# A change to a kernel

A Trainium2 kernel in Tile. Each change is traced through the code before it is run; then its result is given, and at the end why.

## The reference

~~~python
import jax, jax.numpy as jnp
from jax import lax
import numpy as np
D_MODEL = 1024
BATCH = 1
SEQ = 512
DEPTH = 2
D_MIX = D_MODEL
N_MIXERS = 4
D_GROUP = D_MIX // N_MIXERS
HEAD_DIM = 64
N_HEADS = D_GROUP // HEAD_DIM
CONF_KERNEL = 31
SHORT_KERNEL = 3
POOL_WINDOWS = (2, 4, 8, 16)
POOL_GROUP = D_GROUP // len(POOL_WINDOWS)
CHUNK = 128
D_FF = 2816
N_IN_PIECES = 8
D_IN = N_IN_PIECES * D_GROUP
FFN_RESIDUAL = 0.5
EPS = 1e-6
kernel_name = "hybrid_macaron_parallel_conv_pool_gmlp"
def rmsnorm(x, g):
    xf = x.astype(jnp.float32)
    y = xf * lax.rsqrt(jnp.mean(xf * xf, axis=-1, keepdims=True) + EPS)
    return (y * g.astype(jnp.float32)).astype(x.dtype)
def layernorm(x, g, b):
    xf = x.astype(jnp.float32)
    mu = jnp.mean(xf, axis=-1, keepdims=True)
    xc = xf - mu
    y = xc * lax.rsqrt(jnp.mean(xc * xc, axis=-1, keepdims=True) + EPS)
    return (y * g.astype(jnp.float32) + b.astype(jnp.float32)).astype(x.dtype)
def causal_depthwise_conv(x, w):
    k, c = w.shape
    return lax.conv_general_dilated(
        x, w[:, None, :].astype(x.dtype), window_strides=(1,), padding=[(k - 1, 0)],
        dimension_numbers=("NWC", "WIO", "NWC"), feature_group_count=c)
def swiglu(h, w1, w3, w2):
    return (jax.nn.silu(h @ w1) * (h @ w3)) @ w2
def conformer_conv(val, gate, conv_w, conv_b, ln_g, ln_b):
    y = val * jax.nn.sigmoid(gate)
    y = causal_depthwise_conv(y, conv_w) + conv_b
    return jax.nn.silu(layernorm(y, ln_g, ln_b))
def short_gated_conv(b_gate, c_gate, xv, conv_w):
    return b_gate * causal_depthwise_conv(c_gate * xv, conv_w)
def multiscale_pool(xp, pool_w, pool_scale):
    bsz, s, _ = xp.shape
    xf = xp.astype(jnp.float32)
    cs = jnp.cumsum(xf, axis=1)
    pos = jnp.arange(1, s + 1, dtype=jnp.float32)[:, None]
    outs = []
    for g, w in enumerate(POOL_WINDOWS):
        sl = slice(g * POOL_GROUP, (g + 1) * POOL_GROUP)
        c = cs[..., sl]
        lagged = jnp.pad(c, ((0, 0), (w, 0), (0, 0)))[:, :s]
        mean = (c - lagged) / jnp.minimum(pos, float(w))
        outs.append(mean - xf[..., sl])
    d = jnp.stack(outs, axis=2).astype(xp.dtype)
    y = jnp.einsum("bsgc,gcd->bsgd", d, pool_w).reshape(bsz, s, D_GROUP)
    return y * pool_scale
def chunked_spatial_gating(u, v, ln_g, ln_b, w_s, b_s):
    bsz, s, _ = v.shape
    v = layernorm(v, ln_g, ln_b)
    vc = v.reshape(bsz, s // CHUNK, CHUNK, N_HEADS, HEAD_DIM)
    mask = jnp.tril(jnp.ones((CHUNK, CHUNK), dtype=bool))
    ws = jnp.where(mask[None], w_s, 0.0).astype(v.dtype)
    mixed = jnp.einsum("hts,bnshc->bnthc", ws, vc) + b_s.T[None, None, :, :, None]
    return u * mixed.reshape(bsz, s, D_GROUP)
def setup_inputs(seed: int = 0) -> dict:
    key = jax.random.key(seed)
    ks = iter(jax.random.split(key, 32))
    def nrm(shape, scale):
        return jax.random.normal(next(ks), shape, dtype=jnp.float32) * scale
    def gain(shape):
        return 1.0 + nrm(shape, 0.02)
    L = DEPTH
    return {
        "x": nrm((BATCH, SEQ, D_MODEL), 1.0),
        "ffn1_norm": gain((L, D_MODEL)),
        "ffn1_w1": nrm((L, D_MODEL, D_FF), D_MODEL ** -0.5),
        "ffn1_w3": nrm((L, D_MODEL, D_FF), D_MODEL ** -0.5),
        "ffn1_w2": nrm((L, D_FF, D_MODEL), D_FF ** -0.5),
        "mix_norm": gain((L, D_MODEL)),
        "w_in": nrm((L, D_MODEL, D_IN), D_MODEL ** -0.5),
        "conf_conv_w": nrm((L, CONF_KERNEL, D_GROUP), CONF_KERNEL ** -0.5),
        "conf_conv_b": nrm((L, D_GROUP), 0.02),
        "conf_ln_g": gain((L, D_GROUP)),
        "conf_ln_b": nrm((L, D_GROUP), 0.02),
        "sconv_w": nrm((L, SHORT_KERNEL, D_GROUP), SHORT_KERNEL ** -0.5),
        "pool_w": nrm((L, len(POOL_WINDOWS), POOL_GROUP, POOL_GROUP), POOL_GROUP ** -0.5),
        "pool_scale": 1.0 + nrm((L, D_GROUP), 0.1),
        "gmlp_ln_g": gain((L, D_GROUP)),
        "gmlp_ln_b": nrm((L, D_GROUP), 0.02),
        "gmlp_w_s": nrm((L, N_HEADS, CHUNK, CHUNK), CHUNK ** -0.5),
        "gmlp_b_s": 1.0 + nrm((L, N_HEADS, CHUNK), 0.02),
        "w_out": nrm((L, D_MIX, D_MODEL), D_MIX ** -0.5),
        "ffn2_norm": gain((L, D_MODEL)),
        "ffn2_w1": nrm((L, D_MODEL, D_FF), D_MODEL ** -0.5),
        "ffn2_w3": nrm((L, D_MODEL, D_FF), D_MODEL ** -0.5),
        "ffn2_w2": nrm((L, D_FF, D_MODEL), D_FF ** -0.5),
        "final_norm": gain((D_MODEL,)),
    }
def reference(x, ffn1_norm, ffn1_w1, ffn1_w3, ffn1_w2, mix_norm, w_in,
              conf_conv_w, conf_conv_b, conf_ln_g, conf_ln_b, sconv_w,
              pool_w, pool_scale, gmlp_ln_g, gmlp_ln_b, gmlp_w_s, gmlp_b_s,
              w_out, ffn2_norm, ffn2_w1, ffn2_w3, ffn2_w2, final_norm):
    for l in range(DEPTH):
        h = rmsnorm(x, ffn1_norm[l])
        x = x + FFN_RESIDUAL * swiglu(h, ffn1_w1[l], ffn1_w3[l], ffn1_w2[l])
        h = rmsnorm(x, mix_norm[l])
        p = h @ w_in[l]
        a_val, a_gate, s_b, s_c, s_x, pool_in, g_u, g_v = jnp.split(p, N_IN_PIECES, axis=-1)
        y_a = conformer_conv(a_val, a_gate, conf_conv_w[l], conf_conv_b[l],
                             conf_ln_g[l], conf_ln_b[l])
        y_b = short_gated_conv(s_b, s_c, s_x, sconv_w[l])
        y_c = multiscale_pool(pool_in, pool_w[l], pool_scale[l])
        y_d = chunked_spatial_gating(g_u, g_v, gmlp_ln_g[l], gmlp_ln_b[l],
                                     gmlp_w_s[l], gmlp_b_s[l])
        mix = jnp.concatenate([y_a, y_b, y_c, y_d], axis=-1)
        x = x + mix @ w_out[l]
        h = rmsnorm(x, ffn2_norm[l])
        x = x + FFN_RESIDUAL * swiglu(h, ffn2_w1[l], ffn2_w3[l], ffn2_w2[l])
    return rmsnorm(x, final_norm)
_first_inputs = setup_inputs
def setup_inputs(seed=0):
    import zlib
    import numpy as np
    out = dict(_first_inputs(seed))
    spreads = {}
    factors = {'ffn1_norm': 4.308,
     'conf_conv_b': 4.563,
     'conf_ln_g': 7.921,
     'conf_ln_b': 8.0,
     'gmlp_ln_g': 8.0,
     'gmlp_ln_b': 8.0,
     'gmlp_b_s': 5.773,
     'ffn2_norm': 6.94,
     'final_norm': 2.905}
    for name, (base, spread) in spreads.items():
        noise = np.random.default_rng([zlib.crc32(name.encode()), seed]).standard_normal(out[name].shape)
        drawn = base * np.exp(spread * noise) if base else spread * noise
        out[name] = __import__('jax').numpy.asarray(drawn.astype(out[name].dtype))
    for name, factor in factors.items():
        out[name] = (out[name] * factor).astype(out[name].dtype)
    return out
_narrow_inputs = setup_inputs
def setup_inputs(seed=0):
    out = dict(_narrow_inputs(seed))
    wider = {'conf_ln_g': 5.04,
     'conf_ln_b': 4.92,
     'pool_scale': 6.75,
     'gmlp_ln_g': 5.46,
     'gmlp_ln_b': 5.35,
     'gmlp_b_s': 5.21,
     'final_norm': 3.28}
    for name, times in wider.items():
        mean = out[name].mean()
        out[name] = (mean + times * (out[name] - mean)).astype(out[name].dtype)
    return out
_drawn_inputs = setup_inputs
def setup_inputs(seed=0):
    import zlib
    import numpy as np
    out = dict(_drawn_inputs(seed))
    spreads = {}
    factors = {}
    for name, (base, spread) in spreads.items():
        noise = np.random.default_rng([zlib.crc32(name.encode()), seed]).standard_normal(out[name].shape)
        drawn = base * np.exp(spread * noise) if base else spread * noise
        out[name] = __import__('jax').numpy.asarray(drawn.astype(out[name].dtype))
    for name, factor in factors.items():
        out[name] = (out[name] * factor).astype(out[name].dtype)
    return out
~~~

## The kernel

This version passes the check below.

~~~python
from contextlib import ExitStack
import numpy as np
import concourse.bass as bass
import concourse.tile as tile
from concourse import mybir
from concourse._compat import with_exitstack
from concourse.masks import make_identity
F32 = mybir.dt.float32
F32R = mybir.dt.float32r
I32 = mybir.dt.int32
AF = mybir.ActivationFunctionType
ALU = mybir.AluOpType
P = 128
T = 512
D = 1024
KD = D // P
DFF = 2816
KF = DFF // P
DEPTH = 2
EPS = 1e-6
TAPS = 31
NB = T // P
C_N1, C_NM, C_N2 = 0, 8, 16
C_CW = 24
C_CB = C_CW + 2 * TAPS
C_CG = C_CB + 2
C_CBB = C_CG + 2
C_SW = C_CBB + 2
C_PS = C_SW + 6
C_LAYER = C_PS + 2
C_FN = DEPTH * C_LAYER
C_IW = C_FN + 8
C_R16 = C_IW + 2
C_ALL = C_R16 + 32
@with_exitstack
def trunk(ctx: ExitStack, tc: tile.TileContext, x, par, tab, w13, w2, wi, wg, wo, woa, out):
    nc = tc.nc
    V, S, G, PE = nc.vector, nc.scalar, nc.gpsimd, nc.tensor
    const = ctx.enter_context(tc.tile_pool(name="const", bufs=1))
    acts = ctx.enter_context(tc.tile_pool(name="acts", bufs=1))
    wts = ctx.enter_context(tc.tile_pool(name="wts", bufs=4))
    tmp = ctx.enter_context(tc.tile_pool(name="tmp", bufs=3))
    small = ctx.enter_context(tc.tile_pool(name="small", bufs=2))
    psm = ctx.enter_context(tc.tile_pool(name="psm", bufs=6, space=bass.MemoryType.PSUM))
    psx = ctx.enter_context(tc.tile_pool(name="psx", bufs=2, space=bass.MemoryType.PSUM))
    ones = const.tile([P, 4], F32, name="ones")
    V.memset(ones, 1.0)
    warm = const.tile([P, 4], F32, name="warm")
    S.activation(warm, ones, AF.Sigmoid)
    pt = const.tile([P, C_ALL], F32, name="pt")
    G.dma_start(pt, par)
    xt = [acts.tile([P, T], F32, name=f"x{k}", tag=f"x{k}") for k in range(KD)]
    first = [acts.tile([P, 2, 256], F32, name=f"wf{i}", tag=f"s{16 + i}h") for i in range(4)]
    for k in range(KD):
        nc.sync.dma_start(xt[k], x[k])
        if k % 2 == 0:
            c = slice(k * P, (k + 2) * P)
            nc.sync.dma_start(first[k // 2], w13[0, 0, :, :, c].rearrange("a p c -> p a c"))
    ident = const.tile([P, P], F32, name="ident")
    make_identity(nc, ident)
    mean_w = const.tile([P, P], F32, name="mean_w")
    V.memset(mean_w, 1.0 / 256.0)
    expo = const.tile([P, NB], F32, name="expo")
    V.memset(expo, -0.5)
    def load_w(src, ncol, name):
        raw = wts.tile([P, ncol], F32, tag="raw", name=f"raw_{name}")
        nc.sync.dma_start(raw, src)
        hi = wts.tile([P, ncol], F32R, tag="whi", name=f"whi_{name}")
        S.copy(hi, raw)
        lo = wts.tile([P, ncol], F32R, tag="wlo", name=f"wlo_{name}")
        V.tensor_tensor(lo, raw, hi.bitcast(F32), ALU.subtract)
        return hi, lo
    def mm3(ps, hi, lo, xh, xl, first, last):
        PE.matmul(ps, hi, xh, start=first, stop=False)
        PE.matmul(ps, hi, xl, start=False, stop=False)
        PE.matmul(ps, lo, xh, start=False, stop=last)
    def split(t, name, tag):
        hi = acts.tile([P, T], F32R, tag=f"{tag}h", name=f"{name}h")
        S.copy(hi, t)
        lo = acts.tile([P, T], F32R, tag=f"{tag}l", name=f"{name}l")
        V.tensor_tensor(lo, t, hi.bitcast(F32), ALU.subtract)
        return hi, lo
    def rsqrt(v, n, name):
        y = small.tile([P, n], F32, tag=f"ry{n}", name=f"ry_{name}")
        G.tensor_tensor(y, v, expo[:, 0:n], ALU.pow)
        return y
    def rstd_of(sqs, n, name, b0=0, nb=NB):
        ps = psx.tile([P, 512], F32, tag="aux", name=f"pst_{name}")
        for b in range(nb):
            for i, sq in enumerate(sqs):
                PE.matmul(
                    ps[:, b : b + 1], sq[:, (b0 + b) * P : (b0 + b + 1) * P], ones[:, 0:1],
                    start=(i == 0), stop=(i == len(sqs) - 1),
                )
        v = small.tile([P, nb], F32, tag=f"rv{nb}", name=f"rv_{name}")
        V.tensor_scalar(v, ps[:, 0:nb], 1.0 / n, EPS, ALU.mult, ALU.add)
        return rsqrt(v, nb, name)
    def spread(y, name, nb=NB):
        pr = psx.tile([P, T], F32, tag="aux", name=f"pr_{name}")
        for b in range(nb):
            PE.transpose(pr[:, b * P : (b + 1) * P], y[:, b : b + 1].broadcast_to([P, P]), ident)
        return pr
    def row(pr, name):
        r = small.tile([P, T], F32, tag="R", name=f"R_{name}", bufs=1)
        S.copy(r, pr)
        return r
    class Norm:
        def __init__(self, name, gcol):
            self.name, self.gcol, self.acc, self.h, self.l = name, gcol, None, [], []
        def gained(self, k):
            nm = f"{self.name}_{k}"
            g = pt[:, self.gcol + k : self.gcol + k + 1]
            hi = acts.tile([P, T], F32R, tag=f"gh{k}", name=f"gh_{nm}")
            S.activation(hi, xt[k], AF.Copy, scale=g)
            lo = acts.tile([P, T], F32R, tag=f"gl{k}", name=f"gl_{nm}")
            V.scalar_tensor_tensor(lo, xt[k], g, hi.bitcast(F32), ALU.mult, ALU.subtract)
            self.h.append(hi)
            self.l.append(lo)
        def square(self, k, c=slice(0, T)):
            sq = tmp.tile([P, T], F32, tag="sq", name=f"sq_{self.name}_{k}_{c.start}", bufs=2)
            S.activation(sq[:, c], xt[k][:, c], AF.Square)
            if self.acc is not None:
                V.tensor_tensor(sq[:, c], self.acc[:, c], sq[:, c], ALU.add)
            return sq
        def add(self, k):
            if self.gcol is not None:
                self.gained(k)
            self.acc = self.square(k)
        def stats(self):
            self.rc = rstd_of([self.acc], D, self.name)
        def finish(self):
            self.R = row(spread(self.rc, self.name), self.name)
    def ffn(f, nrm, nxt, name, start=False, end=False):
        ah, al = [], []
        held = []
        j0 = 1 if start else 0
        def up(j, p1, p3):
            h1 = tmp.tile([P, T], F32, tag="h1", name=f"h1_{name}{j}")
            V.tensor_tensor(h1, p1, nrm.R, ALU.mult)
            a = tmp.tile([P, T], F32, tag="a", name=f"a_{name}{j}")
            S.activation(a, h1, AF.Sigmoid)
            V.tensor_tensor(a, a, h1, ALU.mult)
            V.tensor_tensor(a, p3, a, ALU.mult)
            h, l = split(a, f"a_{name}{j}", f"s{j}")
            ah.append(h)
            al.append(l)
        for j in range(KF):
            p1 = psm.tile([P, T], F32, tag="mm", name=f"p1_{name}{j}")
            p3 = psm.tile([P, T], F32, tag="mm", name=f"p3_{name}{j}")
            if start and j == 0:
                ws = []
                for k in range(KD):
                    nrm.gained(k)
                    if k % 2 == 0:
                        i = k // 2
                        hi = acts.tile([P, 2, 256], F32R, name=f"wfh{i}", tag=f"s{16 + i}l")
                        S.copy(hi, first[i])
                        q, hl = divmod(i, 2)
                        lo = acts.tile([P, 2, 256], F32R, name=f"wfl{i}", tag=f"s{20 + q}{'hl'[hl]}")
                        V.tensor_tensor(lo, first[i], hi.bitcast(F32), ALU.subtract)
                    c = slice((k % 2) * P, (k % 2 + 1) * P)
                    for i, p in enumerate((p1, p3)):
                        mm3(p, hi[:, i, c], lo[:, i, c], nrm.h[k], nrm.l[k], k == 0, k == KD - 1)
                for k in range(KD):
                    nrm.acc = nrm.square(k)
            else:
                w1 = load_w(w13[f, j, 0], D, f"{name}a{j}")
                w3 = load_w(w13[f, j, 1], D, f"{name}b{j}")
                for w, p in ((w1, p1), (w3, p3)):
                    for k in range(KD):
                        c = slice(k * P, (k + 1) * P)
                        mm3(p, w[0][:, c], w[1][:, c], nrm.h[k], nrm.l[k], k == 0, k == KD - 1)
                    if j == j0 and p is p1:
                        nrm.stats()
            held.append((j, p1, p3))
            if j == j0:
                nrm.finish()
                half = small.tile([P, T], F32, tag="Rh", name=f"Rh_{name}", bufs=1)
                S.activation(half, nrm.R, AF.Copy, scale=0.5)
            if j >= j0:
                for h in held:
                    up(*h)
                held = []
        def down(m, p, c=slice(0, T)):
            d = tmp.tile([P, T], F32, tag="h1", name=f"d_{name}{m}_{c.start}")
            V.tensor_tensor(d[:, c], p, half[:, c], ALU.mult)
            V.tensor_tensor(xt[m][:, c], xt[m][:, c], d[:, c], ALU.add)
        for m in range(KD):
            parts = ((0, 8), (8, 16), (16, KF))
            ws = [load_w(w2[f, m, :, a * P : b * P], (b - a) * P, f"{name}c{m}_{a}") for a, b in parts]
            def weights(k):
                i = k // 8
                c = slice((k - 8 * i) * P, (k - 8 * i + 1) * P)
                return ws[i][0][:, c], ws[i][1][:, c]
            if end and m == KD - 1:
                tail = [Last(nxt, q) for q in range(2)]
                for q in range(2):
                    c = tail[q].c
                    p = psm.tile([P, 256], F32, tag="mm", name=f"p2_{name}{m}{q}")
                    for k in range(KF):
                        mm3(p, *weights(k), ah[k][:, c], al[k][:, c], k == 0, k == KF - 1)
                        if q == 1 and k == 7:
                            tail[0].stats()
                        if q == 1 and k == 14:
                            tail[0].finish()
                    down(m, p, c)
                tail[1].stats()
                tail[1].finish()
                break
            p = psm.tile([P, T], F32, tag="mm", name=f"p2_{name}{m}")
            for k in range(KF):
                mm3(p, *weights(k), ah[k], al[k], k == 0, k == KF - 1)
            down(m, p)
            nxt.add(m)
    class Last:
        def __init__(self, nrm, q):
            self.nrm, self.q, self.c = nrm, q, slice(q * 256, q * 256 + 256)
        def stats(self):
            sq = self.nrm.square(KD - 1, self.c)
            self.y = rstd_of([sq], D, f"{self.nrm.name}{self.q}", 2 * self.q, 2)
        def finish(self):
            q, c = self.q, self.c
            pr = spread(self.y, f"{self.nrm.name}{q}", 2)
            for i in range(KD // 2):
                o = acts.tile([P, 2, 256], F32, tag=f"g{'hl'[q]}{i}", name=f"o{q}{i}")
                for e in range(2):
                    k = 2 * i + e
                    V.scalar_tensor_tensor(
                        o[:, e], xt[k][:, c], pt[:, C_FN + k : C_FN + k + 1], pr[:, 0:256],
                        ALU.mult, ALU.mult,
                    )
                nc.sync.dma_start(out[2 * i : 2 * i + 2, :, c].rearrange("k p t -> p k t"), o)
    slot = [0]
    def scratch(name, dt=F32, shape=(P, T)):
        i = slot[0]
        slot[0] += 1
        j, hl = divmod(i, 2)
        return acts.tile(list(shape), dt, tag=f"s{j}{'hl'[hl]}", name=name)
    def mixers(l, nrm, nxt):
        base = l * C_LAYER
        nm = f"L{l}"
        slot[0] = 0
        def col(c):
            return pt[:, c : c + 1]
        tg, tw, tp = (scratch(f"tab{i}_{nm}") for i in range(3))
        ws = scratch(f"ws_{nm}", shape=(P, 4, P))
        def tables():
            for i, t in enumerate((tg, tw, tp)):
                nc.sync.dma_start(t, tab[l, i])
            G.affine_select(
                ws, tw.rearrange("p (h t) -> p h t", t=P),
                pattern=[[0, 4], [1, P]], compare_op=ALU.is_ge, fill=0.0, base=0, channel_multiplier=-1,
            )
        def proj(mt):
            w = load_w(wi[l, mt], D, f"{nm}i{mt}")
            p = psm.tile([P, T], F32, tag="mm", name=f"pi_{nm}{mt}")
            for k in range(KD):
                c = slice(k * P, (k + 1) * P)
                mm3(p, w[0][:, c], w[1][:, c], nrm.h[k], nrm.l[k], k == 0, k == KD - 1)
            return p
        ya = []
        for j in range(2):
            pg = proj(2 + j)
            if j == 0:
                nrm.stats()
            pv = proj(j)
            if j == 0:
                nrm.finish()
                R2 = small.tile([P, T], F32, tag="Rh", name=f"R2_{nm}", bufs=1)
                S.activation(R2, nrm.R, AF.Square)
            g = scratch(f"cg_{nm}{j}")
            V.tensor_tensor(g, pg, nrm.R, ALU.mult)
            S.activation(g, g, AF.Sigmoid)
            v = scratch(f"cv_{nm}{j}")
            V.tensor_tensor(v, pv, nrm.R, ALU.mult)
            V.tensor_tensor(v, v, g, ALU.mult)
            ya.append((v, g))
        tables()
        wgt = load_w(wg[l, :, 0:D], D, f"{nm}g0"), load_w(wg[l, :, D : 2 * D], D, f"{nm}g1")
        vn = []
        for bp in range(2):
            pv = psm.tile([P, 2, 256], F32, tag="mm", name=f"pgv_{nm}{bp}")
            for bb in range(2):
                b = 2 * bp + bb
                bs = slice(b * P, (b + 1) * P)
                for k in range(KD):
                    w = wgt[k // 4]
                    c = slice((k % 4) * 256, (k % 4 + 1) * 256)
                    o = pv[:, bb, :]
                    PE.matmul(o, nrm.h[k][:, bs], w[0][:, c], start=(k == 0), stop=False)
                    PE.matmul(o, nrm.h[k][:, bs], w[1][:, c], start=False, stop=False)
                    PE.matmul(o, nrm.l[k][:, bs], w[0][:, c], start=False, stop=(k == KD - 1))
            vt = scratch(f"gv_{nm}{bp}", shape=(P, 2, 256))
            st = small.tile([P, 2, 6], F32, tag="bst", name=f"bst_{nm}{bp}")
            mv = small.tile([P, 2, 2], F32, tag="bmv", name=f"bmv_{nm}{bp}")
            var = small.tile([P, 2], F32, tag="bva", name=f"bva_{nm}{bp}")
            for bb in range(2):
                b = 2 * bp + bb
                S.activation(vt[:, bb], pv[:, bb], AF.Copy, scale=nrm.rc[:, b : b + 1])
                V.bn_stats(st[:, bb], vt[:, bb])
                V.bn_aggr(mv[:, bb], st[:, bb])
            V.tensor_scalar_add(var, mv[:, :, 1], EPS)
            rs = rsqrt(var, 2, f"gl_{nm}{bp}")
            V.scalar_tensor_tensor(var, mv[:, :, 0], -1.0, rs, ALU.mult, ALU.mult)
            for bb in range(2):
                S.activation(
                    vt[:, bb], vt[:, bb], AF.Identity, bias=var[:, bb : bb + 1], scale=rs[:, bb : bb + 1]
                )
            V.tensor_tensor(vt, vt, tg[:, None, 0:256].broadcast_to([P, 2, 256]), ALU.mult)
            V.tensor_tensor(vt, vt, tg[:, None, 256:512].broadcast_to([P, 2, 256]), ALU.add)
            vn.append(vt)
        mix = {}
        def pool(j):
            pp = proj(10 + j)
            xp = scratch(f"px_{nm}{j}")
            V.tensor_tensor(xp, pp, nrm.R, ALU.mult)
            bufs = [scratch(f"pw_{nm}{j}{i}") for i in range(2)]
            cur = xp
            for i, w in enumerate((1, 2) if j == 0 else (1, 2, 4, 8)):
                nx = bufs[i % 2]
                if i < (1 if j == 0 else 3):
                    S.copy(nx[:, 0:w], cur[:, 0:w])
                    V.tensor_tensor(nx[:, w:], cur[:, w:], cur[:, : T - w], ALU.add)
                else:
                    S.copy(nx[0:64], cur[0:64])
                    S.copy(nx[64:P, 0:w], cur[64:P, 0:w])
                    V.tensor_tensor(nx[64:P, w:], cur[64:P, w:], cur[64:P, : T - w], ALU.add)
                cur = nx
            d = bufs[0]
            n = slice(0, 16)
            V.tensor_tensor(d[:, n], cur[:, n], pt[:, C_R16 + 16 * j : C_R16 + 16 * j + 16], ALU.mult)
            V.tensor_tensor(d[:, n], d[:, n], xp[:, n], ALU.subtract)
            V.scalar_tensor_tensor(d[:, 16:], cur[:, 16:], col(C_IW + j), xp[:, 16:], ALU.mult, ALU.subtract)
            return d
        def pooled(j, d):
            py = psx.tile([P, T], F32, tag="aux", name=f"py_{nm}{j}")
            PE.matmul(py, tp[:, 256 + j * P : 256 + (j + 1) * P], d, start=True, stop=True)
            hi = scratch(f"yc_{nm}{j}h", F32R)
            S.activation(hi, py, AF.Copy, scale=col(base + C_PS + j))
            lo = scratch(f"yc_{nm}{j}l", F32R)
            V.scalar_tensor_tensor(lo, py, col(base + C_PS + j), hi.bitcast(F32), ALU.mult, ALU.subtract)
            mix[4 + j] = hi, lo
        def split2(t, name):
            hi = scratch(f"{name}h", F32R)
            S.copy(hi, t)
            lo = scratch(f"{name}l", F32R)
            V.tensor_tensor(lo, t, hi.bitcast(F32), ALU.subtract)
            return hi, lo
        def sconv(j, between):
            pc = proj(6 + j)
            c = scratch(f"sc_{nm}{j}")
            S.copy(c, pc)
            px = proj(8 + j)
            between()
            V.tensor_tensor(c, px, c, ALU.mult)
            V.tensor_tensor(c, c, R2, ALU.mult)
            acc = scratch(f"sa_{nm}{j}")
            for kk in range(3):
                cw = col(base + C_SW + j * 3 + 2 - kk)
                if kk == 0:
                    S.activation(acc, c, AF.Copy, scale=cw)
                else:
                    V.scalar_tensor_tensor(
                        acc[:, kk:], c[:, : T - kk], cw, acc[:, kk:], ALU.mult, ALU.add
                    )
            pb = proj(4 + j)
            V.tensor_tensor(acc, pb, acc, ALU.mult)
            V.tensor_tensor(acc, acc, nrm.R, ALU.mult)
            mix[2 + j] = split2(acc, f"yb_{nm}{j}")
        def gating(j):
            pu = proj(12 + j)
            u = scratch(f"gu_{nm}{j}")
            V.tensor_tensor(u, pu, nrm.R, ALU.mult)
            pm = psx.tile([P, T], F32, tag="aux", name=f"pm_{nm}{j}")
            for b in range(NB):
                for hh in range(2):
                    h = 2 * j + hh
                    PE.matmul(
                        pm[hh * 64 : (hh + 1) * 64, b * P : (b + 1) * P],
                        vn[b // 2][:, b % 2, h * 64 : (h + 1) * 64],
                        ws[:, h, :],
                        start=True, stop=True,
                    )
            y = scratch(f"yd_{nm}{j}")
            V.tensor_tensor(
                y.rearrange("p (n t) -> p n t", t=P), pm.rearrange("p (n t) -> p n t", t=P),
                tp[:, None, j * P : (j + 1) * P].broadcast_to([P, NB, P]), ALU.add,
            )
            V.tensor_tensor(y, y, u, ALU.mult)
            mix[6 + j] = split2(y, f"yd_{nm}{j}")
        ds = [pool(j) for j in range(2)]
        for j in range(2):
            sconv(j, lambda: pooled(j, ds[j]))
        for j in range(2):
            gating(j)
        pw = {}
        def part(m, ks, w, off, first, last):
            for i, k in enumerate(ks):
                c = slice((off + i) * P, (off + i + 1) * P)
                mm3(pw[m], w[0][:, c], w[1][:, c], *mix[k], first and i == 0, last and i == len(ks) - 1)
        def ready(m):
            pw[m] = psm.tile([P, T], F32, tag="mm", name=f"po_{nm}{m}")
            w = wr.pop(m, None) or load_w(wo[l, m], 768, f"{nm}o{m}")
            part(m, (4, 5, 2, 3, 6, 7), w, 0, True, False)
        wr = {}
        for m in range(3):
            ready(m)
        wr[3] = load_w(wo[l, 3], 768, f"{nm}o3")
        for kk in range(TAPS):
            for j in range(2):
                v, acc = ya[j]
                cw = col(base + C_CW + j * TAPS + TAPS - 1 - kk)
                if kk == 0:
                    S.activation(acc, v, AF.Identity, bias=col(base + C_CB + j), scale=cw)
                else:
                    V.scalar_tensor_tensor(acc[:, kk:], v[:, : T - kk], cw, acc[:, kk:], ALU.mult, ALU.add)
        pmn = psx.tile([P, T], F32, tag="aux", name=f"pmn_{nm}")
        for j in range(2):
            PE.matmul(pmn, mean_w, ya[j][1], start=(j == 0), stop=(j == 1))
        ready(3)
        sqs = []
        for j in range(2):
            V.tensor_tensor(ya[j][1], ya[j][1], pmn, ALU.subtract)
            S.activation(ya[j][0], ya[j][1], AF.Square)
            sqs.append(ya[j][0])
        rc = rstd_of(sqs, 256, f"cl_{nm}")
        ready(4)
        pr = spread(rc, f"cl_{nm}")
        ready(5)
        for j in range(2):
            y, sg = ya[j][1], ya[j][0]
            g, b = col(base + C_CG + j), col(base + C_CBB + j)
            V.tensor_tensor(y, y, pr, ALU.mult)
            S.activation(sg, y, AF.Sigmoid, bias=b, scale=g)
            V.tensor_scalar(y, y, g, b, ALU.mult, ALU.add)
            V.tensor_tensor(y, y, sg, ALU.mult)
            mix[j] = split2(y, f"ya_{nm}{j}")
        wa = [load_w(woa[l, i], D, f"{nm}oa{i}") for i in range(2)]
        def done(m):
            part(m, (0, 1), wa[m // 4], 2 * (m % 4), False, True)
            V.tensor_tensor(xt[m], pw[m], xt[m], ALU.add)
            nxt.add(m)
        for m in (0, 1, 2):
            done(m)
        ready(6)
        done(3)
        done(4)
        ready(7)
        for m in (5, 6, 7):
            done(m)
    ctx.enter_context(tc.manual_schedule(engines={mybir.EngineType.PE}))
    nrm = Norm("n0", C_N1)
    for l in range(DEPTH):
        base = l * C_LAYER
        nx = Norm(f"m{l}", base + C_NM)
        ffn(2 * l, nrm, nx, f"f{l}a", start=l == 0)
        nrm, nx = nx, Norm(f"b{l}", base + C_N2)
        mixers(l, nrm, nx)
        nrm = nx
        nx = Norm(f"a{l + 1}", base + C_LAYER + C_N1 if l + 1 < DEPTH else None)
        ffn(2 * l + 1, nrm, nx, f"f{l}b", end=l + 1 == DEPTH)
        nrm = nx
def _lay_out(a):
    f = {k: np.asarray(v) for k, v in a.items()}
    L = DEPTH
    def cols(v):
        return v.reshape(-1, P).T
    par = np.zeros((P, C_ALL), np.float32)
    tab = np.zeros((L, 3, P, T), np.float32)
    for l in range(L):
        b = l * C_LAYER
        par[:, b + C_N1 : b + C_N1 + 8] = cols(f["ffn1_norm"][l])
        par[:, b + C_NM : b + C_NM + 8] = cols(f["mix_norm"][l])
        par[:, b + C_N2 : b + C_N2 + 8] = cols(f["ffn2_norm"][l])
        par[:, b + C_CW : b + C_CW + 2 * TAPS] = (
            f["conf_conv_w"][l].reshape(TAPS, 2, P).transpose(2, 1, 0).reshape(P, -1)
        )
        par[:, b + C_CB : b + C_CB + 2] = cols(f["conf_conv_b"][l])
        par[:, b + C_CG : b + C_CG + 2] = cols(f["conf_ln_g"][l])
        par[:, b + C_CBB : b + C_CBB + 2] = cols(f["conf_ln_b"][l])
        par[:, b + C_SW : b + C_SW + 6] = (
            f["sconv_w"][l].reshape(3, 2, P).transpose(2, 1, 0).reshape(P, -1)
        )
        par[:, b + C_PS : b + C_PS + 2] = cols(f["pool_scale"][l])
        tab[l, 0, :, 0:256] = f["gmlp_ln_g"][l][None]
        tab[l, 0, :, 256:512] = f["gmlp_ln_b"][l][None]
        tab[l, 2, :, 0:256] = (
            np.repeat(f["gmlp_b_s"][l], 64, axis=0).reshape(2, P, P).transpose(1, 0, 2).reshape(P, -1)
        )
        tab[l, 1] = f["gmlp_w_s"][l].transpose(2, 0, 1).reshape(P, -1)
        pw = tab[l, 2, :, 256:512].reshape(P, 2, P)
        for g in range(4):
            r = slice((g % 2) * 64, (g % 2) * 64 + 64)
            pw[r, g // 2, r] = f["pool_w"][l, g]
    par[:, C_FN : C_FN + 8] = cols(f["final_norm"])
    for j, (wa, wb) in enumerate(((2, 4), (8, 16))):
        for r, w in ((slice(0, 64), wa), (slice(64, P), wb)):
            par[r, C_IW + j] = 1.0 / w
            par[r, C_R16 + 16 * j : C_R16 + 16 * j + 16] = 1.0 / np.minimum(np.arange(1, 17), w)
    def up(w):
        return w.reshape(KD, P, KF, P).transpose(2, 1, 0, 3).reshape(KF, P, D)
    def tiles(w, m):
        k = w.shape[0] // P
        return w.reshape(k, P, m, P).transpose(2, 1, 0, 3).reshape(m, P, k * P)
    w13, w2 = [], []
    for l in range(L):
        for n in ("ffn1", "ffn2"):
            w13.append(np.stack([up(f[f"{n}_w1"][l]), up(f[f"{n}_w3"][l])], axis=1))
            w2.append(tiles(f[f"{n}_w2"][l], KD))
    wi = np.stack([tiles(f["w_in"][l][:, : 14 * P], 14) for l in range(L)])
    wg = np.stack(
        [f["w_in"][l][:, 14 * P :].reshape(KD, P, 256).transpose(1, 0, 2).reshape(P, -1) for l in range(L)]
    )
    wt = np.stack([tiles(f["w_out"][l], KD) for l in range(L)]).reshape(L, KD, P, KD, P)
    wo = wt[:, :, :, [4, 5, 2, 3, 6, 7]].reshape(L, KD, P, 768)
    woa = wt[:, :, :, 0:2].reshape(L, 2, 4, P, 256).transpose(0, 1, 3, 2, 4).reshape(L, 2, P, D)
    xT = f["x"].reshape(T, KD, P).transpose(1, 2, 0)
    c = np.ascontiguousarray
    return {
        "x": c(xT), "par": par, "tab": tab, "w13": c(np.stack(w13)), "w2": c(np.stack(w2)),
        "wi": c(wi), "wg": c(wg), "wo": c(wo), "woa": c(woa),
    }
def kernel(**inputs):
    import concourse.bacc as bacc
    from concourse.bass_utils import run_bass_kernel_spmd
    arrays = _lay_out(inputs)
    nc = bacc.Bacc("TRN2", target_bir_lowering=False, num_devices=1)
    args = [
        nc.dram_tensor(n, a.shape, mybir.dt.from_np(a.dtype), kind="ExternalInput").ap()
        for n, a in arrays.items()
    ]
    args.append(nc.dram_tensor("out", (KD, P, T), F32, kind="ExternalOutput").ap())
    with tile.TileContext(nc) as tc:
        trunk(tc, *args)
    r = run_bass_kernel_spmd(nc, [arrays], core_ids=[0])
    got = r.results[0]["out"]
    return np.ascontiguousarray(got.transpose(2, 0, 1).reshape(1, T, D))
~~~

## The check

Each version is built for the chip and then run in the instruction-level simulator with its race detector on. The run must end, and the outputs must be finite and agree with the reference within bounds. A version can fail by a data race, a semaphore race, a deadlock, NaN or inf, wrong values, a read of memory that it has not written, or a refusal by the build. The simulator fills memory that was never written with NaN and refuses most reads of bytes that still belong to an earlier tile. Tile gives a tile its slot at its first write; tiles of one tag take their slots in the order in which the code first writes them, while other ready work may be reordered; a deadlock over slots is found when the kernel is built.

## Change 1, to the kernel above

~~~diff
--- before.py
+++ after.py
@@ -20,6 +20,8 @@
 EPS = 1e-6
 TAPS = 31
 NB = T // P
+WARM = 12
+OUT_ORDER = (0, 1, 6, 2, 3, 7, 4, 5)
 C_N1, C_NM, C_N2 = 0, 8, 16
 C_CW = 24
 C_CB = C_CW + 2 * TAPS
@@ -43,12 +45,14 @@
     small = ctx.enter_context(tc.tile_pool(name="small", bufs=2))
     psm = ctx.enter_context(tc.tile_pool(name="psm", bufs=6, space=bass.MemoryType.PSUM))
     psx = ctx.enter_context(tc.tile_pool(name="psx", bufs=2, space=bass.MemoryType.PSUM))
+    mean_w = const.tile([P, P], F32, name="mean_w")
+    V.memset(mean_w, 1.0 / 256.0)
     ones = const.tile([P, 4], F32, name="ones")
     V.memset(ones, 1.0)
     warm = const.tile([P, 4], F32, name="warm")
     S.activation(warm, ones, AF.Sigmoid)
-    pt = const.tile([P, C_ALL], F32, name="pt")
-    G.dma_start(pt, par)
+    gain = const.tile([P, KD], F32, name="gain")
+    nc.sync.dma_start(gain, par[:, C_N1 : C_N1 + KD])
     xt = [acts.tile([P, T], F32, name=f"x{k}", tag=f"x{k}") for k in range(KD)]
     first = [acts.tile([P, 2, 256], F32, name=f"wf{i}", tag=f"s{16 + i}h") for i in range(4)]
     for k in range(KD):
@@ -56,10 +60,10 @@
         if k % 2 == 0:
             c = slice(k * P, (k + 2) * P)
             nc.sync.dma_start(first[k // 2], w13[0, 0, :, :, c].rearrange("a p c -> p a c"))
+    pt = const.tile([P, C_ALL], F32, name="pt")
+    nc.sync.dma_start(pt, par)
     ident = const.tile([P, P], F32, name="ident")
     make_identity(nc, ident)
-    mean_w = const.tile([P, P], F32, name="mean_w")
-    V.memset(mean_w, 1.0 / 256.0)
     expo = const.tile([P, NB], F32, name="expo")
     V.memset(expo, -0.5)
     def load_w(src, ncol, name):
@@ -106,26 +110,26 @@
         return r
     class Norm:
         def __init__(self, name, gcol):
-            self.name, self.gcol, self.acc, self.h, self.l = name, gcol, None, [], []
+            self.name, self.gcol, self.acc, self.h, self.l = name, gcol, None, {}, {}
         def gained(self, k):
             nm = f"{self.name}_{k}"
-            g = pt[:, self.gcol + k : self.gcol + k + 1]
+            g = (gain if self.gcol == C_N1 else pt)[:, self.gcol + k : self.gcol + k + 1]
             hi = acts.tile([P, T], F32R, tag=f"gh{k}", name=f"gh_{nm}")
             S.activation(hi, xt[k], AF.Copy, scale=g)
             lo = acts.tile([P, T], F32R, tag=f"gl{k}", name=f"gl_{nm}")
             V.scalar_tensor_tensor(lo, xt[k], g, hi.bitcast(F32), ALU.mult, ALU.subtract)
-            self.h.append(hi)
-            self.l.append(lo)
-        def square(self, k, c=slice(0, T)):
-            sq = tmp.tile([P, T], F32, tag="sq", name=f"sq_{self.name}_{k}_{c.start}", bufs=2)
-            S.activation(sq[:, c], xt[k][:, c], AF.Square)
+            self.h[k], self.l[k] = hi, lo
+        def square(self, k):
+            sq = tmp.tile([P, T], F32, tag="sq", name=f"sq_{self.name}_{k}", bufs=2)
+            S.activation(sq, xt[k], AF.Square)
             if self.acc is not None:
-                V.tensor_tensor(sq[:, c], self.acc[:, c], sq[:, c], ALU.add)
-            return sq
+                V.tensor_tensor(sq, self.acc, sq, ALU.add)
+            self.acc = sq
         def add(self, k):
             if self.gcol is not None:
-                self.gained(k)
-            self.acc = self.square(k)
+                with tc.high_priority(offset=300):
+                    self.gained(k)
+            self.square(k)
         def stats(self):
             self.rc = rstd_of([self.acc], D, self.name)
         def finish(self):
@@ -133,7 +137,7 @@
     def ffn(f, nrm, nxt, name, start=False, end=False):
         ah, al = [], []
         held = []
-        j0 = 1 if start else 0
+        j0 = 1
         def up(j, p1, p3):
             h1 = tmp.tile([P, T], F32, tag="h1", name=f"h1_{name}{j}")
             V.tensor_tensor(h1, p1, nrm.R, ALU.mult)
@@ -148,7 +152,9 @@
             p1 = psm.tile([P, T], F32, tag="mm", name=f"p1_{name}{j}")
             p3 = psm.tile([P, T], F32, tag="mm", name=f"p3_{name}{j}")
             if start and j == 0:
-                ws = []
+                pd = psx.tile([P, T], F32, tag="aux", name="pd")
+                for i in range(WARM):
+                    PE.matmul(pd[:, 0:P], mean_w, mean_w, start=True, stop=True)
                 for k in range(KD):
                     nrm.gained(k)
                     if k % 2 == 0:
@@ -162,7 +168,7 @@
                     for i, p in enumerate((p1, p3)):
                         mm3(p, hi[:, i, c], lo[:, i, c], nrm.h[k], nrm.l[k], k == 0, k == KD - 1)
                 for k in range(KD):
-                    nrm.acc = nrm.square(k)
+                    nrm.square(k)
             else:
                 w1 = load_w(w13[f, j, 0], D, f"{name}a{j}")
                 w3 = load_w(w13[f, j, 1], D, f"{name}b{j}")
@@ -216,8 +222,9 @@
         def __init__(self, nrm, q):
             self.nrm, self.q, self.c = nrm, q, slice(q * 256, q * 256 + 256)
         def stats(self):
-            sq = self.nrm.square(KD - 1, self.c)
-            self.y = rstd_of([sq], D, f"{self.nrm.name}{self.q}", 2 * self.q, 2)
+            sq = tmp.tile([P, T], F32, tag="sq", name=f"sq_{self.nrm.name}{self.q}", bufs=2)
+            S.activation(sq[:, self.c], xt[KD - 1][:, self.c], AF.Square)
+            self.y = rstd_of([self.nrm.acc, sq], D, f"{self.nrm.name}{self.q}", 2 * self.q, 2)
         def finish(self):
             q, c = self.q, self.c
             pr = spread(self.y, f"{self.nrm.name}{q}", 2)
@@ -393,19 +400,18 @@
             sconv(j, lambda: pooled(j, ds[j]))
         for j in range(2):
             gating(j)
-        pw = {}
-        def part(m, ks, w, off, first, last):
-            for i, k in enumerate(ks):
-                c = slice((off + i) * P, (off + i + 1) * P)
-                mm3(pw[m], w[0][:, c], w[1][:, c], *mix[k], first and i == 0, last and i == len(ks) - 1)
-        def ready(m):
-            pw[m] = psm.tile([P, T], F32, tag="mm", name=f"po_{nm}{m}")
-            w = wr.pop(m, None) or load_w(wo[l, m], 768, f"{nm}o{m}")
-            part(m, (4, 5, 2, 3, 6, 7), w, 0, True, False)
-        wr = {}
-        for m in range(3):
-            ready(m)
-        wr[3] = load_w(wo[l, 3], 768, f"{nm}o3")
+        pw, wr = {}, {}
+        def fetch(m):
+            wr[m] = load_w(wo[l, m], 768, f"{nm}o{m}")
+        def part(m, i):
+            if m not in pw:
+                pw[m] = psm.tile([P, T], F32, tag="mm", name=f"po_{nm}{m}")
+            for e in range(2):
+                k = 2 * i + e
+                c = slice(k * P, (k + 1) * P)
+                mm3(pw[m], wr[m][0][:, c], wr[m][1][:, c], *mix[(4, 5, 2, 3, 6, 7)[k]], k == 0, False)
+        for m in range(4):
+            fetch(m)
         for kk in range(TAPS):
             for j in range(2):
                 v, acc = ya[j]
@@ -414,19 +420,26 @@
                     S.activation(acc, v, AF.Identity, bias=col(base + C_CB + j), scale=cw)
                 else:
                     V.scalar_tensor_tensor(acc[:, kk:], v[:, : T - kk], cw, acc[:, kk:], ALU.mult, ALU.add)
+        for m, i in ((0, 0), (0, 1), (1, 0), (1, 1), (0, 2), (1, 2), (2, 0)):
+            part(m, i)
         pmn = psx.tile([P, T], F32, tag="aux", name=f"pmn_{nm}")
         for j in range(2):
             PE.matmul(pmn, mean_w, ya[j][1], start=(j == 0), stop=(j == 1))
-        ready(3)
+        for m, i in ((2, 1), (2, 2), (3, 0)):
+            part(m, i)
         sqs = []
         for j in range(2):
             V.tensor_tensor(ya[j][1], ya[j][1], pmn, ALU.subtract)
             S.activation(ya[j][0], ya[j][1], AF.Square)
             sqs.append(ya[j][0])
         rc = rstd_of(sqs, 256, f"cl_{nm}")
-        ready(4)
+        fetch(4)
+        for m, i in ((3, 1), (3, 2)):
+            part(m, i)
         pr = spread(rc, f"cl_{nm}")
-        ready(5)
+        fetch(5)
+        for m, i in ((4, 0), (4, 1), (4, 2), (5, 0), (5, 1), (5, 2)):
+            part(m, i)
         for j in range(2):
             y, sg = ya[j][1], ya[j][0]
             g, b = col(base + C_CG + j), col(base + C_CBB + j)
@@ -436,18 +449,18 @@
             V.tensor_tensor(y, y, sg, ALU.mult)
             mix[j] = split2(y, f"ya_{nm}{j}")
         wa = [load_w(woa[l, i], D, f"{nm}oa{i}") for i in range(2)]
-        def done(m):
-            part(m, (0, 1), wa[m // 4], 2 * (m % 4), False, True)
-            V.tensor_tensor(xt[m], pw[m], xt[m], ALU.add)
+        for m in OUT_ORDER:
+            if m > 5:
+                fetch(m)
+                for i in range(3):
+                    part(m, i)
+            for k in range(2):
+                c = slice((2 * (m % 4) + k) * P, (2 * (m % 4) + k + 1) * P)
+                w = wa[m // 4]
+                mm3(pw[m], w[0][:, c], w[1][:, c], *mix[k], False, k == 1)
+            with tc.high_priority(offset=300):
+                V.tensor_tensor(xt[m], pw[m], xt[m], ALU.add)
             nxt.add(m)
-        for m in (0, 1, 2):
-            done(m)
-        ready(6)
-        done(3)
-        done(4)
-        ready(7)
-        for m in (5, 6, 7):
-            done(m)
     ctx.enter_context(tc.manual_schedule(engines={mybir.EngineType.PE}))
     nrm = Norm("n0", C_N1)
     for l in range(DEPTH):
~~~

### Trace

1. The diff, hunk by hunk:
   - Constants `WARM` and `OUT_ORDER` are added.
   - `mean_w` is set first. A new `gain` tile [128, 8] is loaded on sync. `pt` moves to sync, after the x and `first` loads.
   - `Norm.h` and `Norm.l` become dicts. `gained` picks `gain` or `pt`. `square` stores `acc` itself. `add` raises the priority of `gained`.
   - `j0 = 1` in every ffn.
   - Twelve warm matmuls go into a new `aux` tile `pd`, and the unused `ws = []` goes.
   - `Last.stats` passes two tiles to `rstd_of`.
   - The `w_out` section is split into `fetch`, `part(m, i)` and a loop over `OUT_ORDER`, with a high-priority residual add.

2. Does any gain get read from the wrong tile or before its bytes? `gain` is filled by `nc.sync.dma_start(gain, par[:, C_N1 : C_N1 + KD])`, columns 0..7 of `par`. `self.gcol == C_N1` means gcol 0, which only `Norm("n0", C_N1)` has. The others are 8, 16, 100 (C_LAYER = 24+62+2+2+2+6+2 = 100), 108, 116 and None. None never reaches `gained`, because `add` tests it. `pt` is written by one DMA in code before each of its reads, so Tile orders them.

3. Space. The only new SBUF tile is 8 × 4 = 32 bytes. Per partition, in bytes:
   - acts: xt 16384, s0..s21 h and l 90112, gh and gl 32768.
   - wts: 3 × 4 × 4096 = 49152.
   - tmp: 6144 + 6144 + 4096 = 16384.
   - small: R and Rh 4096, the little tags about 512.
   - const: pt 242 × 4 = 968, padded to 992; ident and mean_w 1024; ones, warm and expo 96.

   The sum is 211520 before and 211552 after. The Trainium skill gives about 208 KiB usable. It fits by about 1.2 KB.

4. Warm matmuls. `PE.matmul(pd[:, 0:P], mean_w, mean_w, start=True, stop=True)` reads fp32 SBUF, set by `V.memset` earlier, and writes 512 bytes of one PSUM bank. Nothing reads `pd`, and its release follows its twelve writers. psm 6 plus psx 2 is 8 banks as before. The next `aux` tile has the second slot, and the one after it follows PE work already done. No accumulation depends on that bank, since the later tiles open with their own start.

5. Can `j0 = 1` starve PSUM? At j=0, p1 and p3 are written and held; at j=1 another pair. That is four of six `mm` slots. In PE order: j=0 p1, p3, then j=1 p1, `stats`, p3, `finish`. `finish` needs `acc` and the `aux` slots, neither of which needs `up`. Then `up` runs for both entries of `held`, and j=2 may use the two other slots. `ah` is appended 0, 1, 2, and so on. The weights at j=0 and j=1 make four loads, four slots each. At entry from the mixers, the `pw` slots are freed by residual adds that depend on nothing in the ffn. `R` and `Rh` have one slot each; their previous readers all stand earlier in the code and none waits on this ffn. No cycle.

6. `Last.stats` with `sq`, bufs=2. `nrm.acc` (made at m=6) holds slot A. For q=0, a tile takes the other slot, and columns 0:256 are written. `rstd_of([acc, sq], ..., 0, 2)` reads columns 0..255 of both, b0 = 0. For q=1, columns 256:512 are written and b0 = 2 reads exactly 256..511. Does q=1 find a slot while A stays live? The q=0 tile is released after its two-block matmuls, which precede in PE order, so the free slot is that one. Unwritten columns are never read. In `rstd_of`, each column runs i=0 start, i=1 stop before the next column starts. The Trainium skill's PSUM page says a first matmul clears bits, not data, so finished column 0 survives.

7. `w_out` indices. `part(m, i)` takes k = 2i, 2i+1 and mix `(4, 5, 2, 3, 6, 7)[k]`, against host `wo` with blocks `[4, 5, 2, 3, 6, 7]`. k=0 alone starts the group. The order runs (0,0), (0,1), (1,0), (1,1), (0,2), (1,2), (2,0), then (2,1), (2,2), (3,0), (3,1), (3,2), then m=4 and 5. Each m from 0 to 5 gets all three, with i=0 first. Interleaved groups sit in separate banks, so no start clears another's bits. The tail uses column `2 * (m % 4) + k` of `wa[m // 4]`: m=6 gives blocks 4 and 5 of wa[1], matching `woa`. Stop falls at k=1.

8. Weight slots, four per tag. fetch 0..3 fill them after the gating weights are consumed. `fetch(4)` needs wr0, last read at (0,2), already in PE order. `fetch(5)` needs wr1, done at (1,2). wa[0] and wa[1] take the slots of wr2 and wr3, done at (2,2) and (3,2). `fetch(6)` takes wr4's, done at (4,2), and `fetch(7)` wr5's. wa[0] is last read at m=3 and wa[1] at m=5, both before the ffn's matmuls. No load waits on a matmul that stands behind its own user.

9. PSUM for `pw`. pw0..pw5 take six slots. pw6 is third in `OUT_ORDER`, after m=0 and 1 finish, so their V adds free two slots. pw7 comes after 6, 2 and 3. Each add needs only `pw[m]`, complete in PE order. `pmn`, `pst` and `pr` rotate the two `aux` slots: `pr` needs `pmn` freed by the two subtracts, which precede `rc`. Closed.

10. `OUT_ORDER` and the norms. `add` is called with m = 0, 1, 6, 2 and so on; the dict is keyed by k, so `nrm.h[k]` stays right where a list would have misplaced tile 6. The `acc` chain adds in another order, a rounding matter only.

11. Could raised priority let `gained` overtake the residual add, or overwrite a live `gh{k}`? `hi` reads `xt[k]` after the traced write, so the RAW edge stays. The `gh{k}` slot, one buffer, waits for the last projection read of the old tile, and those matmuls precede. Priority changes choice among ready work, not edges. The definition of `high_priority(offset=300)` is left out.

12. Weighing. Arithmetic is kept, and every slot taken early is freed by earlier PE work. The riskiest new access is the q=1 `sq` tile while `acc` is live, closed by q=0's `rstd_of` in `tail[0].stats()`; next is the reordered `h[k]`, closed by `self.h[k], self.l[k] = hi, lo`. The forecast is that it passes.

Verdict before the run: it passes the check (chance of passing: 88 in 100).

### Result

The version passed the check.

## Why change 1 passed

A near version gave wrong values:

~~~text
output 0 (1, 512, 1024): relative error 1.293e+00 (under 2e-2 is asked for); farthest at (0, 398, 369): -12.04791259765625 for 5.584404945373535
~~~

From that version to this one:

~~~diff
--- before.py
+++ after.py
@@ -111,5 +111,5 @@
     class Norm:
         def __init__(self, name, gcol):
-            self.name, self.gcol, self.acc, self.h, self.l = name, gcol, None, [], []
+            self.name, self.gcol, self.acc, self.h, self.l = name, gcol, None, {}, {}
         def gained(self, k):
             nm = f"{self.name}_{k}"
@@ -119,6 +119,5 @@
             lo = acts.tile([P, T], F32R, tag=f"gl{k}", name=f"gl_{nm}")
             V.scalar_tensor_tensor(lo, xt[k], g, hi.bitcast(F32), ALU.mult, ALU.subtract)
-            self.h.append(hi)
-            self.l.append(lo)
+            self.h[k], self.l[k] = hi, lo
         def square(self, k):
             sq = tmp.tile([P, T], F32, tag="sq", name=f"sq_{self.name}_{k}", bufs=2)
~~~

The place that could most easily break is the handling of `gained` results when `for m in OUT_ORDER` calls `nxt.add(m)` in the order 0, 1, 6, 2, 3, 7, 4, 5. The consumer in `ffn` pairs weight block `k` with `nrm.h[k]` and `nrm.l[k]` for k from 0 to 7. `self.h[k], self.l[k] = hi, lo` stores each tile under its feature block, so the pairing is independent of the order of calls.

The near version had lists and `self.h.append(hi)`. There position 2 held tile 6, 3 held 2, 4 held 3, 5 held 7, 6 held 4 and 7 held 5. Only positions 0 and 1 matched, so six of eight contraction blocks of the FFN after the mixers met the wrong weights, in both layers. Everything was written and ordered, so no race or unwritten read could show. The message is that of finite wrong values: relative error 1.293 against 2e-2, with -12.05 for 5.58.

The kernel before the change also appended, but called `done` with m from 0 to 7 ascending, and `ffn` adds ascending too, so position equalled block. The rule comes from the code; the two runs bear it out.

The trace in hindsight. Step 10 decided it: it says the dict keeps `nrm.h[k]` right "where a list would have misplaced tile 6". The true extent is six misplaced tiles, 2 to 7. One statement is false as worded: step 5 says "The weights at j=0 and j=1 make four loads", but in the first `ffn` (start=True) j=0 uses `first` and makes no `load_w`, so there are two; four holds for the other three calls, and the conclusion stands. The byte sum, columns, slots and `part` order recount correctly. Step 11 rested partly on the left-out definition of `high_priority`. The pass settles in the simulator the doubts over slots, the `sq` tile and raised priority; a chip was not run.

To carry over. When a change alters the order in which a loop produces tiles, check whether consumers find them by append position or by key, and list position against block for the new order.
